# Pre-permuted storage of the three later adaLN scale rows in DRAM, with their own completion semaphore, and an earlier release of the ada tiles in the MoE prologue

A Trainium2 kernel in raw Bass, reviewed for correctness before it was run.

## The reference

~~~python
import math
import jax, jax.numpy as jnp
from jax import lax
import numpy as np
D_MODEL = 1024
BATCH = 1
SEQ = 256
DEPTH = 2
N_MIXERS = 2
N_DIFF = (DEPTH + 1) // 2
N_RET = DEPTH // 2
DA_HEADS = 8
DA_HEAD_DIM = 64
DA_V_DIM = 2 * DA_HEAD_DIM
Q_BLOCK = 128
RET_HEADS = 4
RET_DK = 256
RET_DV = 512
RET_CHUNK = 128
N_EXPERTS = 64
TOP_K = 8
N_GROUPS = 8
TOPK_GROUPS = 4
EXPERT_FF = 256
SHARED_FF = 256
ROUTED_SCALE = 2.5
DISPATCH_BLOCK = 128
EPS = 1e-6
kernel_name = "hybrid_diffattn_retnet_moe_adaln"
def rmsnorm(x, g):
    xf = x.astype(jnp.float32)
    y = xf * lax.rsqrt(jnp.mean(xf * xf, axis=-1, keepdims=True) + EPS)
    return (y * g.astype(jnp.float32)).astype(x.dtype)
def alibi_slopes(n_heads):
    return 2.0 ** (-8.0 * jnp.arange(1, n_heads + 1, dtype=jnp.float32) / n_heads)
def diff_attention(xn, w_in, w_out, lq1, lk1, lq2, lk2, subln_g, layer_idx):
    B, S, _ = xn.shape
    H, dh, dv = DA_HEADS, DA_HEAD_DIM, DA_V_DIM
    proj = xn @ w_in
    q, k, v = jnp.split(proj, [2 * H * dh, 4 * H * dh], axis=-1)
    q = q.reshape(B, S, 2 * H, dh).transpose(0, 2, 1, 3) * (dh ** -0.5)
    k = k.reshape(B, S, 2 * H, dh).transpose(0, 2, 1, 3)
    v = v.reshape(B, S, H, dv).transpose(0, 2, 1, 3)
    lam_init = 0.8 - 0.6 * math.exp(-0.3 * layer_idx)
    lam = (jnp.exp(jnp.sum(lq1.astype(jnp.float32) * lk1.astype(jnp.float32)))
           - jnp.exp(jnp.sum(lq2.astype(jnp.float32) * lk2.astype(jnp.float32))) + lam_init)
    slopes2 = jnp.repeat(alibi_slopes(H), 2)
    n_blk = S // Q_BLOCK
    q_blocks = q.reshape(B, 2 * H, n_blk, Q_BLOCK, dh).transpose(2, 0, 1, 3, 4)
    kpos = jnp.arange(S)
    def one_block(args):
        qb, b_idx = args
        qpos = b_idx * Q_BLOCK + jnp.arange(Q_BLOCK)
        dist = (qpos[:, None] - kpos[None, :]).astype(jnp.float32)
        s = jnp.einsum('bhqd,bhkd->bhqk', qb, k).astype(jnp.float32) - slopes2[:, None, None] * dist
        s = jnp.where(dist >= 0, s, -jnp.inf)
        p = jax.nn.softmax(s, axis=-1).reshape(B, H, 2, Q_BLOCK, S)
        a = p[:, :, 0] - lam * p[:, :, 1]
        return jnp.einsum('bhqk,bhkv->bhqv', a.astype(v.dtype), v)
    o = lax.map(one_block, (q_blocks, jnp.arange(n_blk)))
    o = o.transpose(1, 0, 3, 2, 4).reshape(B, S, H, dv)
    o = rmsnorm(o, subln_g) * (1.0 - lam_init)
    return o.reshape(B, S, H * dv) @ w_out
def retention(xn, w_in, w_out, gn_g):
    B, S, _ = xn.shape
    H, dk, dv, C = RET_HEADS, RET_DK, RET_DV, RET_CHUNK
    n_c = S // C
    proj = (xn @ w_in).astype(jnp.float32)
    q, k, v, g = jnp.split(proj, [H * dk, 2 * H * dk, 2 * H * dk + H * dv], axis=-1)
    q = q.reshape(B, n_c, C, H, dk).transpose(1, 0, 3, 2, 4)
    k = k.reshape(B, n_c, C, H, dk).transpose(1, 0, 3, 2, 4) * (dk ** -0.5)
    v = v.reshape(B, n_c, C, H, dv).transpose(1, 0, 3, 2, 4)
    log_g = jnp.log1p(-(2.0 ** (-5.0 - jnp.arange(H, dtype=jnp.float32))))
    idx = jnp.arange(C, dtype=jnp.float32)
    diff = idx[:, None] - idx[None, :]
    decay = jnp.where(diff >= 0, jnp.exp(log_g[:, None, None] * jnp.maximum(diff, 0.0)), 0.0)
    zeta = jnp.exp(log_g[:, None] * (C - 1 - idx))
    xi = jnp.exp(log_g[:, None] * (idx + 1))
    g_c = jnp.exp(log_g * C)
    def step(R, inp):
        qc, kc, vc = inp
        inner = jnp.einsum('bhid,bhjd->bhij', qc, kc) * decay
        o = (jnp.einsum('bhij,bhjv->bhiv', inner, vc)
             + jnp.einsum('bhid,bhdv->bhiv', qc, R) * xi[:, :, None])
        R = g_c[:, None, None] * R + jnp.einsum('bhjd,bhjv->bhdv', kc * zeta[:, :, None], vc)
        return R, o
    R0 = jnp.zeros((B, H, dk, dv), jnp.float32)
    _, o = lax.scan(step, R0, (q, k, v))
    o = o.transpose(1, 0, 3, 2, 4).reshape(B, S, H, dv)
    o = rmsnorm(o, gn_g.reshape(H, dv))
    y = jax.nn.silu(g) * o.reshape(B, S, H * dv)
    return y.astype(xn.dtype) @ w_out
def moe(xm, router_w, router_b, w1, w3, w2, s_w1, s_w3, s_w2):
    B, S, D = xm.shape
    T = B * S
    E, K, BLK = N_EXPERTS, TOP_K, DISPATCH_BLOCK
    xt = xm.reshape(T, D)
    scores = jax.nn.sigmoid((xt @ router_w).astype(jnp.float32))
    choice = scores + router_b.astype(jnp.float32)
    grp = choice.reshape(T, N_GROUPS, E // N_GROUPS)
    grp_score = lax.top_k(grp, 2)[0].sum(-1)
    _, grp_idx = lax.top_k(grp_score, TOPK_GROUPS)
    grp_mask = jax.nn.one_hot(grp_idx, N_GROUPS, dtype=jnp.float32).sum(1) > 0
    choice = jnp.where(jnp.repeat(grp_mask, E // N_GROUPS, axis=1), choice, -jnp.inf)
    _, top_idx = lax.top_k(choice, K)
    top_w = jnp.take_along_axis(scores, top_idx, axis=1)
    top_w = top_w / jnp.sum(top_w, axis=-1, keepdims=True) * ROUTED_SCALE
    A = T * K
    flat_e = top_idx.reshape(A).astype(jnp.int32)
    flat_tok = jnp.arange(A, dtype=jnp.int32) // K
    flat_w = top_w.reshape(A)
    order = jnp.argsort(flat_e)
    e_s, tok_s, w_s = flat_e[order], flat_tok[order], flat_w[order]
    counts = jnp.bincount(flat_e, length=E).astype(jnp.int32)
    starts = jnp.cumsum(counts) - counts
    pad_counts = (counts + BLK - 1) // BLK * BLK
    pad_ends = jnp.cumsum(pad_counts)
    pad_starts = pad_ends - pad_counts
    dest = pad_starts[e_s] + jnp.arange(A, dtype=jnp.int32) - starts[e_s]
    n_blocks = -(-A // BLK) + E
    P = n_blocks * BLK
    buf_tok = jnp.full((P,), T, jnp.int32).at[dest].set(tok_s)
    buf_w = jnp.zeros((P,), jnp.float32).at[dest].set(w_s)
    blk_e = jnp.minimum(jnp.searchsorted(pad_ends, jnp.arange(n_blocks, dtype=jnp.int32) * BLK,
                                         side='right'), E - 1)
    x_pad = jnp.concatenate([xt, jnp.zeros((1, D), xt.dtype)], axis=0)
    def blk_step(acc, inp):
        tok, wgt, e = inp
        xb = x_pad[tok]
        h = jax.nn.silu(xb @ w1[e]) * (xb @ w3[e])
        yb = (h @ w2[e]) * wgt[:, None].astype(xb.dtype)
        return acc.at[tok].add(yb), None
    acc0 = jnp.zeros((T + 1, D), xt.dtype)
    acc, _ = lax.scan(blk_step, acc0,
                      (buf_tok.reshape(n_blocks, BLK), buf_w.reshape(n_blocks, BLK), blk_e))
    shared = (jax.nn.silu(xt @ s_w1) * (xt @ s_w3)) @ s_w2
    return (acc[:T] + shared).reshape(B, S, D)
def setup_inputs(seed: int = 0) -> dict:
    key = jax.random.key(seed)
    ks = jax.random.split(key, 25)
    D, F, SF, E = D_MODEL, EXPERT_FF, SHARED_FF, N_EXPERTS
    nrm = lambda k, shape, s: jax.random.normal(k, shape, jnp.float32) * s
    gain = lambda k, shape: 1.0 + 0.02 * jax.random.normal(k, shape, jnp.float32)
    ret_in = 2 * RET_HEADS * RET_DK + 2 * RET_HEADS * RET_DV
    return {
        "x": nrm(ks[0], (BATCH, SEQ, D), 1.0),
        "c": nrm(ks[1], (BATCH, D), 1.0),
        "norm_mix": gain(ks[2], (DEPTH, D)),
        "norm_ffn": gain(ks[3], (DEPTH, D)),
        "ada_w": nrm(ks[4], (DEPTH, D, 6 * D), 0.5 * D ** -0.5),
        "ada_b": nrm(ks[5], (DEPTH, 6 * D), 0.02),
        "da_w_in": nrm(ks[6], (N_DIFF, D, 6 * DA_HEADS * DA_HEAD_DIM), D ** -0.5),
        "da_w_out": nrm(ks[7], (N_DIFF, DA_HEADS * DA_V_DIM, D), (DA_HEADS * DA_V_DIM) ** -0.5),
        "da_lq1": nrm(ks[8], (N_DIFF, DA_HEAD_DIM), 0.1),
        "da_lk1": nrm(ks[9], (N_DIFF, DA_HEAD_DIM), 0.1),
        "da_lq2": nrm(ks[10], (N_DIFF, DA_HEAD_DIM), 0.1),
        "da_lk2": nrm(ks[11], (N_DIFF, DA_HEAD_DIM), 0.1),
        "da_subln": gain(ks[12], (N_DIFF, DA_V_DIM)),
        "ret_w_in": nrm(ks[13], (N_RET, D, ret_in), D ** -0.5),
        "ret_w_out": nrm(ks[14], (N_RET, RET_HEADS * RET_DV, D), (RET_HEADS * RET_DV) ** -0.5),
        "ret_gn": gain(ks[15], (N_RET, RET_HEADS * RET_DV)),
        "router_w": nrm(ks[16], (DEPTH, D, E), D ** -0.5),
        "router_b": nrm(ks[17], (DEPTH, E), 0.01),
        "exp_w1": nrm(ks[18], (DEPTH, E, D, F), D ** -0.5),
        "exp_w3": nrm(ks[19], (DEPTH, E, D, F), D ** -0.5),
        "exp_w2": nrm(ks[20], (DEPTH, E, F, D), F ** -0.5),
        "sh_w1": nrm(ks[21], (DEPTH, D, SF), D ** -0.5),
        "sh_w3": nrm(ks[22], (DEPTH, D, SF), D ** -0.5),
        "sh_w2": nrm(ks[23], (DEPTH, SF, D), SF ** -0.5),
        "final_norm": gain(ks[24], (D,)),
    }
def reference(x, c, norm_mix, norm_ffn, ada_w, ada_b, da_w_in, da_w_out, da_lq1, da_lk1,
              da_lq2, da_lk2, da_subln, ret_w_in, ret_w_out, ret_gn, router_w, router_b,
              exp_w1, exp_w3, exp_w2, sh_w1, sh_w3, sh_w2, final_norm):
    for i in range(DEPTH):
        mod = jax.nn.silu(c) @ ada_w[i] + ada_b[i]
        sh_a, sc_a, g_a, sh_f, sc_f, g_f = jnp.split(mod[:, None, :], 6, axis=-1)
        h = rmsnorm(x, norm_mix[i]) * (1.0 + sc_a) + sh_a
        j = i // N_MIXERS
        if i % N_MIXERS == 0:
            y = diff_attention(h, da_w_in[j], da_w_out[j], da_lq1[j], da_lk1[j],
                               da_lq2[j], da_lk2[j], da_subln[j], i)
        else:
            y = retention(h, ret_w_in[j], ret_w_out[j], ret_gn[j])
        x = x + g_a * y
        h = rmsnorm(x, norm_ffn[i]) * (1.0 + sc_f) + sh_f
        x = x + g_f * moe(h, router_w[i], router_b[i], exp_w1[i], exp_w3[i], exp_w2[i],
                          sh_w1[i], sh_w3[i], sh_w2[i])
    return rmsnorm(x, final_norm)
_drawn_inputs = setup_inputs
def setup_inputs(seed=0):
    import zlib
    import numpy as np
    out = dict(_drawn_inputs(seed))
    spreads = {}
    factors = {'da_lk1': 4.382, 'da_lq2': 4.776, 'ret_gn': 6.727, 'final_norm': 2.847}
    for name, (base, spread) in spreads.items():
        noise = np.random.default_rng([zlib.crc32(name.encode()), seed]).standard_normal(out[name].shape)
        drawn = base * np.exp(spread * noise) if base else spread * noise
        out[name] = __import__('jax').numpy.asarray(drawn.astype(out[name].dtype))
    for name, factor in factors.items():
        out[name] = (out[name] * factor).astype(out[name].dtype)
    return out
~~~

## The kernel before

This version passed the check below.

Parts that the change does not touch are left out, as marked.

~~~python
import math
from contextlib import ExitStack
import concourse.bass as bass
from concourse import mybir
F32 = mybir.dt.float32
BF16 = mybir.dt.bfloat16
F32R = mybir.dt.float32r
I32 = mybir.dt.int32
ALU = mybir.AluOpType
ACT = mybir.ActivationFunctionType
AX_X = mybir.AxisListType.X
P = 128
EPS = 1e-6
RING = 12
TW = 2048
SLOTS = 64
DA_HEADS, DA_DH = 8, 64
RET_HEADS, RET_DK = 4, 256
GROUPS, TOPG, TOPK = 8, 4, 8
ROUTED_SCALE = 2.5
FAR = 1e30
FIRST = 65536.0
LATER = [(0, 2), (0, 3), (0, 4), (1, 0), (1, 1), (1, 3), (1, 4), (0, 5), (1, 2), (1, 5)]
BESIDE = {3: 0, 6: 1, 9: 2, 10: 3}
# ... lines 25 to 42 left out
def trunk(nc, x, c, norm_mix, norm_ffn, ada_w, ada_b, da_w_in, da_w_out, da_lq1, da_lk1, da_lq2, da_lk2,
          da_subln, ret_w_in, ret_w_out, ret_gn, router_w, router_b, exp_w1, exp_w3, exp_w2,
          sh_w1, sh_w3, sh_w2, final_norm, out):
    _, T, D = x.shape
    TC, KD = T // P, D // P
    E = router_w.shape[2]
    PAIRS = E // 2
    STEPS = PAIRS // 2
    BIG_RANKS = ((0, 2, 0), (2, 5, 8), (5, 6, 4), (6, 10, 14), (10, 11, 6), (11, STEPS, 22))
    NH = D // 512
    LAM_INIT = 0.8 - 0.6 * math.exp(-0.3 * 0)
    DEPTH = 2
    DA_ITEMS = 2 * DA_HEADS
# ... lines 56 to 59 left out
    with ExitStack() as ctx:
        def sb(name, shape, dt=F32):
            return ctx.enter_context(nc.sbuf_tensor(name, shape, dt))
        def sb2(name, width):
            with nc.sbuf_tensor(name + "_r", [P, width], F32R) as as_f32r:
                pass
            return sb(name, [P, width]), as_f32r
        def sem(name):
            return ctx.enter_context(nc.semaphore(name))
        ring, ring_r = zip(*(sb2(f"ring{i}", 2 * TW) for i in range(RING // 2)))
        X = sb("X", [P, TC, D])
# ... lines 71 to 108 left out
        banks = [ctx.enter_context(nc.psum_tensor(f"bank{i}", [P, 512], F32)) for i in range(8)]
        mod_dram = nc.dram_tensor("mod_dram", [DEPTH, 6, D], F32, kind="Internal").ap()
        mrow0 = arena[:, 6144:6656].rearrange("p (s n) -> p s n", s=2)
        brow0 = arena[:, 6912:7424].rearrange("p (s n) -> p s n", s=2)
        nrow0 = arena[:, 7424:7680].rearrange("p (s n) -> p s n", s=1)
        browA = mods[:, 2 * D:2 * D + 768].rearrange("p (s n) -> p s n", s=3)
        row5 = mods[:, 5 * D + 512:5 * D + 768].rearrange("p (s n) -> p s n", s=1)
        nrowA = mods[:, 5 * D:5 * D + 256].rearrange("p (s n) -> p s n", s=1)
        row5_1 = mods[:, 5 * D + 512:5 * D + 768].rearrange("p (s n) -> p s n", s=1)
        row2_1 = arena[:, 2048:2304].rearrange("p (s n) -> p s n", s=1)
        raw2_1 = arena[:, 2304:2560]
        browB = arena[:, 8192:9728].rearrange("p (s n) -> p s n", s=6)
        nrowB = arena[:, 9728:10240].rearrange("p (s n) -> p s n", s=2)
        lvec = arena[:, 11264:11520].rearrange("p (i n) -> p i n", i=4)
# ... lines 123 to 143 left out
        high_before_norm = arena_r[:, 10240:12288]
        scale_row = {1: arena[:, 5120:5120 + D], 2: gains[:, 4, :], 3: decay[:, :, :].rearrange("p h t -> p (h t)")}
        def high_of(key):
            kind, l, i = key
# ... lines 148 to 155 left out
        S = arena_r[:, 5120:5376]
# ... lines 157 to 176 left out
        scoreT = arena[:, 6784:7040]
        w_slot = arena[:, 10208:10209]
        shT = arena[:, 6784:7296].rearrange("p (b t) -> p b t", b=2)
        score = arena[:, 7296:7424].rearrange("p (c e) -> p c e", c=TC)
        choice = arena[:, 7424:7552].rearrange("p (c e) -> p c e", c=TC)
        masked = arena[:, 7552:7680].rearrange("p (c e) -> p c e", c=TC)
        chosen = arena[:, 7680:7808].rearrange("p (c e) -> p c e", c=TC)
        top = arena[:, 7808:7936].rearrange("p (g m) -> p g m", m=8)
        gs = arena[:, 7936:7952].rearrange("p (c g) -> p c g", c=TC)
        cmp1 = arena[:, 7952:8080].rearrange("p (c g m) -> p c g m", c=TC, g=GROUPS)
        cmp2 = arena[:, 8080:8208].rearrange("p (c g m) -> p c g m", c=TC, g=GROUPS)
        grank = arena[:, 8208:8224].rearrange("p (c g) -> p c g", c=TC)
        top8 = arena[:, 8224:8240].rearrange("p (c m) -> p c m", c=TC)
        wsum = arena[:, 8240:8242]
        winv = arena[:, 8242:8244]
        mb = arena[:, 8244:8308].bitcast(BF16).rearrange("p (c e) -> p c e", c=TC)
        rank = arena[:, 10080:10208].rearrange("p (e c) -> p e c", c=TC)
        weight = arena[:, 8436:8564].rearrange("p (c e) -> p c e", c=TC)
        count_at = arena[0:1, 8564:8628]
        cmax = arena[0:1, 8628:8660]
        npf = arena[0:1, 8660:8692]
        npass = arena[0:1, 5568:5600].bitcast(I32)
        rk = arena[:, 5672:5676]
        third = [HH[:, 0:TW], HH[:, TW:2 * TW], mods[:, 0:TW], mods[:, TW:2 * TW], arena[:, 10240:10240 + TW], arena[:, 6784:6784 + TW]]
        third_w13 = [HH[:, :], mods[:, 0:2 * TW]]
        landed = [sem(f"landed{i}") for i in range(RING)]
        third_in = [sem(f"third_in{t}") for t in range(6)]
        tiles_used = sem("tiles_used")
        c_in, consts_in, late_consts_in, x_in = sem("c_in"), sem("consts_in"), sem("late_consts_in"), sem("x_in")
        rows0_in, rowsA_in, rowsB_in = sem("rows0_in"), sem("rowsA_in"), sem("rowsB_in")
        row2_1_in, row5_1_in = sem("row2_1_in"), sem("row5_1_in")
        pool_consts, pool_step = sem("pool_consts"), sem("pool_step")
        rows_zero = sem("rows_zero")
        c_silu, cb_ready = sem("c_silu"), sem("cb_ready")
        ada_done, bank_rows_read, rows_ready, row0_ready = (
            sem(n) for n in ("ada_done", "bank_rows_read", "rows_ready", "row0_ready"))
        mod_T_in = [sem(f"mod_T_in{n}") for n in range(4)]
        w_hi, w_lo, rw_rounded, rw_split, oT_full, oT_hi, oT_split = (
            sem(n) for n in ("w_hi", "w_lo", "rw_rounded", "rw_split", "oT_full", "oT_hi", "oT_split"))
        rows0_turned, rows_stored = sem("rows0_turned"), sem("rows_stored")
        gates_in, gate1_in, last_gain = sem("gates_in"), sem("gate1_in"), sem("last_gain")
        scale_in = {n: sem(f"scale_in{n}") for n in (1, 2, 3)}
        eps_set, sumsq, root, h_ready, h_turned, hT_act, hT_dve, hT_rounded, hT_split = (
            sem(n) for n in ("eps_set", "sumsq", "root", "h_ready", "h_turned", "hT_act", "hT_dve", "hT_rounded", "hT_split"))
        def hT_count(n, k):
            return k // 2 + 1 if n == 0 else 4 + KD * (n - 1) + k + 1
        def in_bank(n, k):
            m, half = (k // 2, k % 2) if n == 0 else (k % 4, k // 4)
            return m, slice(T * half, T * half + T)
        proj_done, proj_out = sem("proj_done"), sem("proj_out")
        scored, s_ready, exp_done, a_ready, a_turned, aT_ready, pv_done, o_ready = (
            sem(n) for n in ("scored", "s_ready", "exp_done", "a_ready", "a_turned", "aT_ready", "pv_done", "o_ready"))
        o_meansq, o_root, o_normed, o_turned, oT_unused = (
            sem(n) for n in ("o_meansq", "o_root", "o_normed", "o_turned", "oT_ready"))
        o_sumsq = sem("o_sumsq")
        lam_sums, lam_exp = sem("lam_sums"), sem("lam_exp")
        decay_arg, decay_exp, decay_ready = sem("decay_arg"), sem("decay_exp"), sem("decay_ready")
        out_done, first_rows_out, x_new = sem("out_done"), sem("first_rows_out"), sem("x_new")
        part_hi, rest_ready, part_mid, parts_ready = (sem(n) for n in ("part_hi", "rest_ready", "part_mid", "parts_ready"))
        scoresT_ready, weights_ready = sem("scoresT_ready"), sem("weights_ready")
        logits_done, scores_ready, chosen_ready, ranks_done, route_ready = (
            sem(n) for n in ("logits_done", "scores_ready", "chosen_ready", "ranks_done", "route_ready"))
        at_rank_ready, experts_placed, limits_ready = (sem(n) for n in ("at_rank_ready", "experts_placed", "limits_ready"))
        sh_gate, sh_up, sh_silu, sh_ready, sh_down = (sem(n) for n in ("sh_gate", "sh_up", "sh_silu", "sh_ready", "sh_down"))
        U = [{n: sem(f"{n}{l}") for n in (
            "cols_ready", "onehot_ready", "wsel_ready", "gathered", "xg_lo", "xg_hi", "w_turned", "S_turned", "w_ready", "up_done", "silu_done",
            "eh_ready", "eh_turned", "ehT_ready", "combined", "S_ready", "down0", "down1", "y_hi", "bank0_read",
            "bank1_read")}
            for l in range(DEPTH)]
        routed_done = sem("routed_done")
        dve_step = sem("dve_step")
        written = sem("written")
        def tile_src(key):
            kind, l, i = key
            if kind == "ada":
                s, q = i // 4, i % 4
                return ada_w[l].rearrange("(p k) n -> p k n", k=KD)[:, 2 * q:2 * q + 2, s * D:(s + 1) * D]
            if kind == "mix_in":
                w, at = (da_w_in[0], MIX0[i]) if l == 0 else (ret_w_in[0], i)
                return w.rearrange("(p k) n -> p k n", k=KD)[:, :, at * 256:(at + 1) * 256]
            if kind == "mix_out":
                w = (da_w_out if l == 0 else ret_w_out)[0]
                return w[i * 256:(i + 1) * 256, :].rearrange("(b p) n -> p b n", p=P)
# ... lines 260 to 369 left out
        def _(pool):
# ... lines 371 to 387 left out
            step(nc.gpsimd.memset(upper[:, :], 1.0))
            step(nc.gpsimd.affine_select(out=upper[:, :], in_=upper[:, :], compare_op=ALU.is_gt, fill=0.0, base=0,
                                         pattern=[[1, P]], channel_multiplier=-1))
            nc.gpsimd.memset(ones[:, :], 1.0)
            nc.gpsimd.tensor_copy(ident16[:, :], ident[:, :])
            step(nc.gpsimd.iota(dist[:, :], pattern=[[-1, T]], base=T - P, channel_multiplier=1,
                                allow_small_or_imprecise_dtypes=True))
            step(nc.gpsimd.affine_select(out=dist[:, :], in_=dist[:, :], compare_op=ALU.is_ge, fill=FAR, base=T - P,
                                         pattern=[[-1, T]], channel_multiplier=1))
            nc.gpsimd.iota(slot_no[:, :], pattern=[[1, SLOTS]], base=0, channel_multiplier=0,
                           allow_small_or_imprecise_dtypes=True)
            nc.gpsimd.iota(pass_base[:, 0:4, :], pattern=[[-SLOTS, 4], [0, TC]], base=0, channel_multiplier=0,
                           allow_small_or_imprecise_dtypes=True)
            nc.gpsimd.iota(pass_base[:, 4:12, :], pattern=[[-SLOTS // 2, 8], [0, TC]], base=0, channel_multiplier=0,
                           allow_small_or_imprecise_dtypes=True)
            for first, last, rank0 in BIG_RANKS:
                nc.gpsimd.iota(rank_at[:, first:last, 0:2], pattern=[[2, last - first], [1, 2]], base=rank0, channel_multiplier=0,
                               allow_small_or_imprecise_dtypes=True)
            nc.gpsimd.iota(rank_at[:, :, 2:4], pattern=[[-2, STEPS], [1, 2]], base=E - 2, channel_multiplier=0,
                           allow_small_or_imprecise_dtypes=True)
            nc.gpsimd.iota(expert_id[:, :], pattern=[[0, 2]], base=0, channel_multiplier=1,
                           allow_small_or_imprecise_dtypes=True)
            step(nc.gpsimd.iota(key_row[:, :], pattern=[[-1, E]], base=0, channel_multiplier=0,
                                allow_small_or_imprecise_dtypes=True))
            step(nc.gpsimd.iota(key_col[:, :], pattern=[[0, 1]], base=0, channel_multiplier=-1,
                                allow_small_or_imprecise_dtypes=True))
            for e, key in enumerate((4 * FIRST, 3 * FIRST, -FIRST, -2 * FIRST, 2 * FIRST, FIRST)):
                step(nc.gpsimd.affine_select(out=key_row[:, :], in_=key_row[:, :], compare_op=ALU.not_equal, fill=key, base=-e,
                                             pattern=[[1, E]], channel_multiplier=0))
                step(nc.gpsimd.affine_select(out=key_col[:, :], in_=key_col[:, :], compare_op=ALU.not_equal, fill=key, base=-e,
                                             pattern=[[0, 1]], channel_multiplier=1))
            step(nc.gpsimd.memset(before[:, :, :], 1.0))
            step(nc.gpsimd.affine_select(out=before[:, :, :], in_=before[:, :, :], compare_op=ALU.is_gt, fill=0.0, base=0,
                                         pattern=[[1, GROUPS], [-1, GROUPS]], channel_multiplier=0))
            nc.gpsimd.memset(ret_s[:, :], 0.0).then_inc(pool_consts, 1)
            def store_rows(l, first, count, ready):
                pool.wait_ge(rows_ready, ready)
                rows = (browA if (l, first) == (0, 2) else row5 if (l, first) == (0, 5) else row2_1 if (l, first) == (1, 2)
                        else row5_1 if (l, first) == (1, 5) else browB[:, first:first + count, :])
                for q in range(4):
                    pool.dma_start(mod_dram[l, first:first + count].rearrange("s (q n) -> q s n", q=4)[q:q + 1],
                                   rows[32 * q:32 * q + 1, :, :]).then_inc(rows_stored, 16)
            def spread(l, s, done):
                pool.dma_start(gains[:, s, :], mod_dram[l, s:s + 1, :].broadcast_to([P, D])).then_inc(done, 16)
            def spread_scale(n):
                l, s = n // 2, 3 * (n % 2) + 1
                pool.dma_start(scale_row[n], mod_dram[l, s:s + 1, :].broadcast_to([P, D])).then_inc(scale_in[n], 16)
            def turn_shift(n):
                l, s = n // 2, 3 * (n % 2)
                pool.dma_start(mod_T[:, l, s, :], mod_dram[l, s].rearrange("(p k) -> p k", k=KD)).then_inc(mod_T_in[n], 16)
            for hd in range(RET_HEADS):
                nc.gpsimd.iota(decay[:, hd, :], pattern=[[1, T]], base=0, channel_multiplier=-1,
                               allow_small_or_imprecise_dtypes=True).then_inc(decay_arg, 1)
            for q in range(4):
                pool.dma_start(browB[32 * q:32 * q + 1, :, :],
                               ada_b[1:2].rearrange("a (s q n) -> q a s n", s=6, q=4)[q]).then_inc(rowsB_in, 16)
                for i, g in enumerate((norm_mix, norm_ffn)):
                    pool.dma_start(nrowB[32 * q:32 * q + 1, i, :], g[1:2, 256 * q:256 * (q + 1)]).then_inc(rowsB_in, 16)
            for i, v in enumerate((da_lq1, da_lk1, da_lq2, da_lk2)):
                pool.dma_start(lvec[:, i, :], v.broadcast_to([P, DA_DH])).then_inc(consts_in, 16)
            pool.dma_start(subg[:, :], da_subln.rearrange("a p -> p a"), allow_slow_non_contiguous=True).then_inc(consts_in, 16)
            for q in range(4):
                pool.dma_start(browA[32 * q:32 * q + 1, :, :],
                               ada_b[0:1].rearrange("a (s q n) -> q a s n", s=6, q=4)[q, :, 2:5]).then_inc(rowsA_in, 16)
                pool.dma_start(row5[32 * q:32 * q + 1, 0, :], ada_b[0:1, 5 * D + 256 * q:5 * D + 256 * (q + 1)]).then_inc(rowsA_in, 16)
                pool.dma_start(nrowA[32 * q:32 * q + 1, 0, :], norm_ffn[0:1, 256 * q:256 * (q + 1)]).then_inc(rowsA_in, 16)
            pool.wait_ge(decay_exp, RET_HEADS)
            for hd in range(RET_HEADS):
                ins = nc.gpsimd.affine_select(out=decay[:, hd, :], in_=decay[:, hd, :], compare_op=ALU.is_ge, fill=0.0,
                                              base=0, pattern=[[1, T]], channel_multiplier=-1)
            ins.then_inc(decay_ready, 1)
            for l in range(DEPTH):
                pool.dma_start(rw[:, :, E * l:E * (l + 1)], router_w[l].rearrange("(p k) e -> p k e", k=KD)).then_inc(late_consts_in, 16)
                pool.dma_start(rb[:, l, :], router_b[l:l + 1, :].broadcast_to([P, E])).then_inc(late_consts_in, 16)
            pool.dma_start(gn[:, :], ret_gn.rearrange("a (c p) -> p (a c)", p=P), allow_slow_non_contiguous=True
                           ).then_inc(late_consts_in, 16)
            store_rows(0, 2, 3, 3)
            store_rows(1, 0, 2, 5)
            store_rows(1, 3, 2, 7)
            pool.wait_ge(rows_stored, 192)
            spread(0, 2, gates_in)
            pool.wait_ge(pv_done, DA_ITEMS)
            spread_scale(1)
            for n in range(1, 4):
                turn_shift(n)
            store_rows(0, 5, 1, 8)
            pool.wait_ge(rows_stored, 256)
            spread(0, 5, gates_in)
            pool.wait_ge(x_new, 2)
            spread_scale(2)
            for l in range(DEPTH):
                u = U[l]
                if l == 1:
                    store_rows(1, 5, 1, 10)
                    pool.wait_ge(rows_stored, 384)
                    spread(1, 5, gates_in)
                pool.wait_ge(chosen_ready, l + 1)
                nc.gpsimd.iota(limits[:, :, 0, :], pattern=[[0, STEPS], [SLOTS, 7]], base=SLOTS, channel_multiplier=0,
                               allow_small_or_imprecise_dtypes=True)
                nc.gpsimd.iota(limits[:, :, 1, :], pattern=[[0, STEPS], [SLOTS // 2, 7]], base=SLOTS // 2, channel_multiplier=0,
                               allow_small_or_imprecise_dtypes=True).then_inc(limits_ready, 1)
                if l == 1:
                    pool.wait_ge(x_new, 6)
                    pool.dma_start(gains[:, 4, :], final_norm.rearrange("(a d) -> a d", a=1).broadcast_to([P, D])
                                   ).then_inc(last_gain, 16)
                pool.wait_ge(route_ready, l + 1)
                unit = pool.alloc_register(f"pool_unit{l}")
                pool.reg_mov(unit, 0)
                with pool.Fori(0, STEPS) as it:
                    for kind in range(2):
                        n = pool.value_load(npass[0:1, bass.ds(it * 2 + kind, 1)], min_val=1, max_val=(4, 8)[kind])
                        pair = [pool.value_load(expert_at[0:1, bass.ds(it * 4 + 2 * kind + j, 1)], min_val=0, max_val=E - 1)
                                for j in range(2)]
                        with pool.Fori(0, n) as i:
                            g = pool.snap(unit, min_val=0, max_val=254)
                            pool.wait_ge(u["S_turned"], g + 1)
                            pool.wait_ge(u["w_turned"], g + 1)
                            for j in range(2):
                                ins = nc.gpsimd.tensor_tensor(
                                    rk[:, TC * j:TC * j + TC], rank.rearrange("p e c -> p (e c)")[:, bass.ds(pair[j] * TC, TC)],
                                    pass_base.rearrange("p a b -> p (a b)")[:, bass.ds(i * TC + 4 * TC * kind, TC)], ALU.add)
                            ins.then_inc(u["cols_ready"], 1)
                            pool.wait_ge(u["cols_ready"], g + 1)
                            pool.reg_add(unit, unit, 1)
# ... lines 512 to 527 left out
                if l == 0:
# ... lines 529 to 534 left out
                    nc.gpsimd.tensor_tensor(row2_1[:, 0, :], raw2_1, row2_1[:, 0, :], ALU.add).then_inc(rows_ready, 1)
                    store_rows(1, 2, 1, 9)
                    pool.wait_ge(x_new, 4)
                    for q in range(4):
                        pool.dma_start(row5_1[32 * q:32 * q + 1, 0, :], ada_b[1:2, 5 * D + 256 * q:5 * D + 256 * (q + 1)]
                                       ).then_inc(row5_1_in, 16)
                    pool.wait_ge(rows_stored, 320)
                    spread(1, 2, gate1_in)
                    pool.wait_ge(s_ready, DA_ITEMS + RET_HEADS)
                    spread_scale(3)
        @block.scalar
        def _(act):
# ... lines 547 to 597 left out
                evict(0)
                round_high(0)
                evict(2)
                round_high(1)
                evict(3)
                round_high(2)
                round_high(3)
            def round_w(*key):
                if key in split:
                    arrived(act, where[key])
                    nc.scalar.copy(high_of(key), slot(where[key])).then_inc(w_hi, 1)
            norm_stats()
            for hd in range(RET_HEADS):
                log_g = math.log1p(-(2.0 ** (-5.0 - hd)))
                act.wait_ge(decay_arg, hd + 1)
                nc.scalar.activation(decay[:, hd, :], decay[:, hd, :], ACT.Exp, scale=log_g).then_inc(decay_exp, 1)
            for s in range(2):
                act.wait_ge(ada_done, s + 1)
                release(4)
            proj = [0]
            def evict_proj(dst, func=None):
                act.wait_ge(proj_done, proj[0] + 1)
                bank = proj0_bank[proj[0]] if proj[0] < 12 else proj1_bank[proj[0] - 12]
                src = bank[:, :].rearrange("p (m t) -> p m t", m=2)
                if func is None:
                    nc.scalar.copy(dst, src).then_inc(proj_out, 1)
                else:
                    nc.scalar.activation(dst, src, func).then_inc(proj_out, 1)
                proj[0] += 1
                release(1)
            def mixer_out(l, i):
                act.wait_ge(out_done, (0 if l == 0 else 4) + i + 1)
                release(1)
                round_w("mix_out", l, i + 2)
            def round_rw(l):
                act.wait_ge(late_consts_in, 16 * 5)
                act.wait_ge(rows_stored, 192)
                nc.scalar.copy(rw_hi, rw[:, :, :]).then_inc(rw_rounded, 1)
            def moe(l):
                norm_stats()
                round_w("shared", l, 1)
                evict_hT()
                release_ada(7 if l == 0 else 9)
                def part_high(tc):
                    nc.scalar.copy(parts[:, tc, 0, :], h[:, tc, :]).then_inc(part_hi, 1)
                part_high(0)
                nc.scalar.activation(lexp[:, 1:2], ident[:, 0:1], ACT.Sigmoid)
                act.wait_ge(logits_done, l + 1)
                nc.scalar.activation(scoreT, banks[5][:, 0:T], ACT.Sigmoid).then_inc(scoresT_ready, 1)
                part_high(1)
                nc.scalar.activation(lexp[:, 0:1], ident[:, 0:1], ACT.Silu)
                act.wait_ge(sh_gate, l + 1)
                nc.scalar.activation(sg, banks[0][:, :], ACT.Silu).then_inc(sh_silu, 1)
                act.wait_ge(sh_up, l + 1)
                release(2)
                for tc in range(TC):
                    act.wait_ge(rest_ready, TC * l + tc + 1)
                    nc.scalar.copy(parts[:, tc, 1, :], h[:, tc, :]).then_inc(part_mid, 1)
                act.wait_ge(sh_down, l + 1)
                release(MOE0[l] - where["shared", l, 2])
                act.wait_ge(route_ready, l + 1)
                u = U[l]
                unit = act.alloc_register(f"act_unit{l}")
                act.reg_mov(unit, 0)
                with act.Fori(0, STEPS) as it:
                    for kind in range(2):
                        n = act.value_load(npass[0:1, bass.ds(it * 2 + kind, 1)], min_val=1, max_val=(4, 8)[kind])
                        F = (256, P)[kind]
                        with act.Fori(0, n):
                            g = act.snap(unit, min_val=0, max_val=254)
                            act.wait_ge(u["gathered"], g * 2 + 1)
                            for k in range(4):
                                to, got = xg[:, k, :], banks[2][:, P * k:P * k + P]
                                if kind == 1:
                                    to = to.rearrange("p (b n) -> p b n", b=2)
                                    got = banks[2][:, P * k:P * k + SLOTS].unsqueeze(1).to_broadcast([P, 2, SLOTS])
                                ins = nc.scalar.activation(to, got, ACT.Identity, bias=mod_T[:, l, 3, k:k + 1])
                                ins.then_inc(u["xg_lo"], 1)
                            act.wait_ge(u["up_done"], g + 1)
                            nc.scalar.activation(sg[:, 0:F], banks[1][:, 0:F], ACT.Silu).then_inc(u["silu_done"], 1)
                            for b in range(2 - kind):
                                act.wait_ge(u["eh_turned"], g * 2 + 1 + kind + b)
                                nc.scalar.copy(ehT[:, b, :], banks[2 - b][:, 0:P]).then_inc(u["ehT_ready"], 1 + kind)
                            for hf in range(NH):
# ... lines 682 to 684 left out
            def evict_aT(n):
                act.wait_ge(a_turned, n + 1)
                W = P * (1 + n % 2)
# ... lines 688 to 707 left out
            def exps(n):
                W = P * (1 + n % 2)
                act.wait_ge(s_ready, n + 1)
                for m in range(2):
                    nc.scalar.activation(da_s[:, n % 2, m, 0:W], da_s[:, n % 2, m, 0:W], ACT.Exp, scale=0.125,
                                         bias=soft[:, 0, n, m:m + 1], accum_out=soft[:, 1, n, m:m + 1]).then_inc(exp_done, 1)
            def release_ada(k):
                act.wait_ge(ada_done, 2 + k + 1)
                release(4)
# ... lines 717 to 720 left out
            for part in range(3):
# ... lines 722 to 730 left out
                square_o(n)
                release_ada(part)
                evict_proj0(i + 2)
                evict_aT(n + 2)
                square_o(n + 1)
                if part == 2:
                    release_ada(3)
                evict_aT(n + 3)
                exps(n + 4)
# ... lines 740 to 744 left out
            square_o(11)
            release_ada(4)
            def evict_oT(m):
                act.wait_ge(o_turned, m + 1)
# ... lines 749 to 758 left out
            square_o(12)
            release_ada(5)
            evict_aT(14)
            square_o(13)
# ... lines 763 to 765 left out
            round_oT(0)
            release_ada(6)
            square_o(14)
            evict_oT(1)
# ... lines 770 to 791 left out
            def evict_proj1(i):
# ... lines 793 to 796 left out
                elif i < 8:
                    if i == 4:
                        act.wait_ge(rows_stored, 320)
                    evict_proj(kT[:, 2 * (i - 4):2 * (i - 4) + 2, :])
                elif i < 16:
# ... lines 802 to 855 left out
        def _(pe):
# ... lines 857 to 930 left out
            def moe(l):
# ... lines 932 to 993 left out
                def step_of(it, nth):
                    for kind in range(2):
# ... lines 996 to 1005 left out
                        W = P // len(lanes)
# ... lines 1007 to 1281 left out
            gate_end(4)
            gate_tile(5)
            gate_half(6, 0)
            ret_turn(2)
            gate_end(6)
            gate_tile(7)
            pe.wait_ge(proj_out, 35)
            pe.wait_ge(oT_full, 4 + 12)
            for i in range(2):
                mix_out(1, i, 8, ret_yT_of)
            ret_turn(3)
            for i in range(2, 8):
                mix_out(1, i, 8, ret_yT_of)
            moe(1)
        @block.vector
        def _(dve):
            steps = [0]
            def step(ins):
                ins.then_inc(dve_step, 1)
                steps[0] += 1
                dve.wait_ge(dve_step, steps[0])
            nc.vector.memset(eps[:, :], EPS).then_inc(eps_set, 1)
            dve.wait_ge(c_silu, 1)
            nc.vector.tensor_copy(cb[:, :, :], cs[:, :].unsqueeze(2).to_broadcast([P, KD, 32])).then_inc(cb_ready, 1)
            norms = [0]
            def norm_root(last=False):
                n = norms[0]
                for tc in range(TC):
                    dve.wait_ge(root, TC * n + tc + 1)
                    step(nc.vector.reciprocal(rs[:, tc:tc + 1], rs[:, tc:tc + 1]))
                    if last:
                        nc.vector.scalar_tensor_tensor(out=h[:, tc, :], in0=X[:, tc, :], scalar=rs[:, tc:tc + 1],
                                                       in1=gains[:, 4, :], op0=ALU.mult, op1=ALU.mult).then_inc(h_ready, 1)
                    elif n == 0:
                        nc.vector.tensor_scalar(h[:, tc, :].rearrange("t (k p) -> t k p", k=KD),
                                                X[:, tc, :].rearrange("t (p k) -> t k p", k=KD), rs[:, tc:tc + 1], None, ALU.mult
                                                ).then_inc(h_ready, 1)
                    else:
                        dve.wait_ge(scale_in[n], 16)
                        nc.vector.scalar_tensor_tensor(out=h[:, tc, :].rearrange("t (k p) -> t k p", k=KD),
                                                       in0=X[:, tc, :].rearrange("t (p k) -> t k p", k=KD), scalar=rs[:, tc:tc + 1],
                                                       in1=scale_row[n].rearrange("t (p k) -> t k p", k=KD),
                                                       op0=ALU.mult, op1=ALU.mult).then_inc(h_ready, 1)
                norms[0] += 1
            def low_part(*key):
                dve.wait_ge(w_hi, split.index(key) + 1)
                nc.vector.tensor_tensor(slot_r(where[key]), slot(where[key]),
                                        high_of(key), ALU.subtract).then_inc(w_lo, 1)
            def evict_hT():
                n = norms[0] - 1
                if n > 0:
                    dve.wait_ge(mod_T_in[n], 16)
                    for k in range(KD):
                        m, at = in_bank(n, k)
                        dve.wait_ge(hT_rounded, hT_count(n, k))
                        nc.vector.scalar_tensor_tensor(out=hT_lo[:, k, :], in0=banks[m][:, at], scalar=mod_T[:, n // 2, 3 * (n % 2), k:k + 1],
                                                       in1=hT_hi[:, k, :], op0=ALU.add, op1=ALU.subtract).then_inc(hT_split, 1)
                    return
                def evict(m):
                    dve.wait_ge(h_turned, m + 1)
                    for k in (2 * m, 2 * m + 1):
                        ins = nc.vector.tensor_scalar(hT_full[:, k, :], banks[m][:, in_bank(0, k)[1]],
                                                      mod_T[:, 0, 1, k:k + 1], mod_T[:, 0, 0, k:k + 1], ALU.mult, ALU.add)
                    ins.then_inc(hT_dve, 1)
                def low(m):
                    dve.wait_ge(hT_rounded, m + 1)
                    nc.vector.tensor_tensor(hT_lo[:, 2 * m:2 * m + 2, :], hT_full[:, 2 * m:2 * m + 2, :],
                                            hT_hi[:, 2 * m:2 * m + 2, :], ALU.subtract).then_inc(hT_split, 1)
                dve.wait_ge(mod_T_in[0], 1)
                evict(1)
                low_part("mix_in", 0, 0)
                for m in range(4):
                    low(m)
            def update_x(gate, parts_done):
                for n, (tc, hf, done, count) in enumerate(parts_done):
                    dve.wait_ge(done, count)
                    ins = nc.vector.tensor_tensor(h[:, tc, 512 * hf:512 * hf + 512], banks[4 + NH * tc + hf][:, :],
                                                  gains[:, gate, 512 * hf:512 * hf + 512], ALU.mult)
                    if hf == NH - 1:
                        step(ins)
                        nc.vector.tensor_tensor(X[:, tc, :], X[:, tc, :], h[:, tc, :], ALU.add).then_inc(x_new, 1)
            def split_rw(l):
                dve.wait_ge(rw_rounded, l + 1)
                nc.vector.tensor_tensor(rw_lo, rw[:, :, :], rw_hi, ALU.subtract).then_inc(rw_split, 1)
            def moe(l):
# ... lines 1367 to 1457 left out
                with dve.Fori(0, STEPS) as it:
                    for kind in range(2):
                        n = dve.value_load(npass[0:1, bass.ds(it * 2 + kind, 1)], min_val=1, max_val=(4, 8)[kind])
                        F, W = (256, P)[kind], (SLOTS, SLOTS // 2)[kind]
# ... lines 1462 to 1504 left out
            def later_rows(k):
# ... lines 1506 to 1512 left out
                if sec == 5:
                    row = (row5, row5_1)[l][:, 0, :]
                else:
                    row = browA[:, sec - 2, :] if l == 0 else browB[:, sec, :]
                dve.wait_ge(ada_done, 2 + k + 1)
                nc.vector.tensor_tensor(row, ada_bank[k][:, 0:256], row, ALU.add).then_inc(bank_rows_read, 1)
                dve.wait_ge(bank_rows_read, k + 1)
                if sec % 3 == 1:
                    gain = nrowA[:, 0, :] if l == 0 else nrowB[:, sec // 3, :]
                    nc.vector.scalar_tensor_tensor(out=row, in0=row, scalar=1.0, in1=gain,
                                                   op0=ALU.add, op1=ALU.mult).then_inc(rows_ready, 1)
                else:
# ... lines 1525 to 1533 left out
            def finish_a(n):
                W = P * (1 + n % 2)
# ... lines 1536 to 1546 left out
            def mask_scores(n):
                hd, qb = n // 2, n % 2
                W = P * (1 + qb)
# ... lines 1550 to 1696 left out
_INS = ["x", "c", "norm_mix", "norm_ffn", "ada_w", "ada_b", "da_w_in", "da_w_out", "da_lq1", "da_lk1", "da_lq2",
        "da_lk2", "da_subln", "ret_w_in", "ret_w_out", "ret_gn", "router_w", "router_b", "exp_w1", "exp_w3",
        "exp_w2", "sh_w1", "sh_w3", "sh_w2", "final_norm"]
_OUTS = [((1, 256, 1024), "float32")]
def kernel(**inputs):
# ... lines 1702 to 1707 left out
    for name in _INS:
        a = _np.ascontiguousarray(inputs[name])
        arrays[f"in_{name}_dram"] = a
        args.append(nc.dram_tensor(f"in_{name}_dram", a.shape, _mybir.dt.from_np(a.dtype), kind="ExternalInput").ap())
    for i, (shape, dtype) in enumerate(_OUTS):
        dt = _mybir.dt.from_np(_np.dtype(dtype))
        args.append(nc.dram_tensor(f"out_{i}_dram", shape, dt, kind="ExternalOutput").ap())
# ... lines 1715 to 1719 left out
~~~

## The change

The scale rows for norms 1 to 3 are written to `mod_dram` already in `(k p)` order, so that the vector engine's normalisation reads `scale_row[n]` contiguously instead of with a stride of `KD`. The remaining rows keep their natural layout and their count on `rows_stored`. The slower element-wise scale stores count on a new semaphore, `scales_stored`, which Pool waits on just before the first scale broadcast. In the MoE prologue the scalar engine hands back the ada weight slots before it evicts the turned h.

~~~diff
--- before.py
+++ after.py
@@ -214,8 +214,9 @@
         w_hi, w_lo, rw_rounded, rw_split, oT_full, oT_hi, oT_split = (
             sem(n) for n in ("w_hi", "w_lo", "rw_rounded", "rw_split", "oT_full", "oT_hi", "oT_split"))
         rows0_turned, rows_stored = sem("rows0_turned"), sem("rows_stored")
         gates_in, gate1_in, last_gain = sem("gates_in"), sem("gate1_in"), sem("last_gain")
+        scales_stored = sem("scales_stored")
         scale_in = {n: sem(f"scale_in{n}") for n in (1, 2, 3)}
         eps_set, sumsq, root, h_ready, h_turned, hT_act, hT_dve, hT_rounded, hT_split = (
             sem(n) for n in ("eps_set", "sumsq", "root", "h_ready", "h_turned", "hT_act", "hT_dve", "hT_rounded", "hT_split"))
         def hT_count(n, k):
@@ -425,9 +426,16 @@
                 rows = (browA if (l, first) == (0, 2) else row5 if (l, first) == (0, 5) else row2_1 if (l, first) == (1, 2)
                         else row5_1 if (l, first) == (1, 5) else browB[:, first:first + count, :])
                 for q in range(4):
                     pool.dma_start(mod_dram[l, first:first + count].rearrange("s (q n) -> q s n", q=4)[q:q + 1],
-                                   rows[32 * q:32 * q + 1, :, :]).then_inc(rows_stored, 16)
+                                   rows[32 * q:32 * q + 1, 0:count, :]).then_inc(rows_stored, 16)
+            def store_scale(n):
+                l, s = n // 2, 3 * (n % 2) + 1
+                row = browA[:, s - 2, :] if l == 0 else browB[:, s, :]
+                for q in range(4):
+                    pool.dma_start(mod_dram[l, s].rearrange("(k q p) -> q p k", q=4, k=KD)[q:q + 1],
+                                   row[32 * q:32 * q + 1, :].rearrange("a (p k) -> a p k", k=KD),
+                                   allow_slow_non_contiguous=True).then_inc(scales_stored, 16)
             def spread(l, s, done):
                 pool.dma_start(gains[:, s, :], mod_dram[l, s:s + 1, :].broadcast_to([P, D])).then_inc(done, 16)
             def spread_scale(n):
                 l, s = n // 2, 3 * (n % 2) + 1
@@ -460,14 +468,18 @@
                 pool.dma_start(rw[:, :, E * l:E * (l + 1)], router_w[l].rearrange("(p k) e -> p k e", k=KD)).then_inc(late_consts_in, 16)
                 pool.dma_start(rb[:, l, :], router_b[l:l + 1, :].broadcast_to([P, E])).then_inc(late_consts_in, 16)
             pool.dma_start(gn[:, :], ret_gn.rearrange("a (c p) -> p (a c)", p=P), allow_slow_non_contiguous=True
                            ).then_inc(late_consts_in, 16)
-            store_rows(0, 2, 3, 3)
-            store_rows(1, 0, 2, 5)
-            store_rows(1, 3, 2, 7)
+            store_rows(0, 2, 2, 3)
+            store_scale(1)
+            store_rows(1, 0, 1, 5)
+            store_scale(2)
+            store_rows(1, 3, 1, 7)
+            store_scale(3)
             pool.wait_ge(rows_stored, 192)
             spread(0, 2, gates_in)
             pool.wait_ge(pv_done, DA_ITEMS)
+            pool.wait_ge(scales_stored, 16 * 4 * 3)
             spread_scale(1)
             for n in range(1, 4):
                 turn_shift(n)
             store_rows(0, 5, 1, 8)
@@ -635,10 +647,10 @@
                 nc.scalar.copy(rw_hi, rw[:, :, :]).then_inc(rw_rounded, 1)
             def moe(l):
                 norm_stats()
                 round_w("shared", l, 1)
+                release_ada(7 if l == 0 else 9)
                 evict_hT()
-                release_ada(7 if l == 0 else 9)
                 def part_high(tc):
                     nc.scalar.copy(parts[:, tc, 0, :], h[:, tc, :]).then_inc(part_hi, 1)
                 part_high(0)
                 nc.scalar.activation(lexp[:, 1:2], ident[:, 0:1], ACT.Sigmoid)
@@ -1319,9 +1331,9 @@
                     else:
                         dve.wait_ge(scale_in[n], 16)
                         nc.vector.scalar_tensor_tensor(out=h[:, tc, :].rearrange("t (k p) -> t k p", k=KD),
                                                        in0=X[:, tc, :].rearrange("t (p k) -> t k p", k=KD), scalar=rs[:, tc:tc + 1],
-                                                       in1=scale_row[n].rearrange("t (p k) -> t k p", k=KD),
+                                                       in1=scale_row[n].rearrange("t (k p) -> t k p", k=KD),
                                                        op0=ALU.mult, op1=ALU.mult).then_inc(h_ready, 1)
                 norms[0] += 1
             def low_part(*key):
                 dve.wait_ge(w_hi, split.index(key) + 1)
~~~

## The check

The check is the build for the chip, then a run in the instruction-level simulator with its race detector on. The run must end, and the outputs must be finite and agree with the reference within bounds. The ways it can end:

A. it passes
B. a data race: two accesses to the same memory (SBUF, PSUM or DRAM) that nothing orders, a PSUM bank conflict among them
C. a semaphore race: a wait that different increments can meet, or an increment or clear that is not ordered with a wait and can change what the wait sees
D. deadlock or hang: instructions wait on each other for ever, whether the build finds the cycle, the simulator stops, or the run times out
E. NaN or inf turns up in an output or on the way
F. wrong values: finite, but they differ from the reference by more than the check allows
G. a read of memory that was never written or still holds another tile's data, or an access out of bounds
H. the build refuses the kernel: no space, an operand or instruction that the hardware rules do not allow, or a check of the builder such as low-precision accumulation
I. the chip stops the program with an error

## The review, before the run

**Layout.** Row quarter q holds natural index d = 256q + 8p' + k, which is (32q + p')·8 + k. The target `"(k q p) -> q p k"` with q=4, k=8 puts it at 128k + 32q + p'. That is position k·128 + p with p = 32q + p', exactly what `scale_row[n].rearrange("t (k p) -> t k p", k=KD)` reads. `in0` keeps its `(p k)` view of X, so the product is right. `turn_shift` reads only sections 0 and 3, which stay natural. The gates (sections 2 and 5) are natural too.

**Row selection.** `store_rows(0, 2, 2, 3)` now takes `browA` rows 0:2, and `store_scale(1)` takes `browA[:, 2]`, which is section 4. For layer 1, `browB` 0 and 3 go the old way and 1 and 4 go through `store_scale`. The `rows_ready` thresholds 3, 5 and 7 match `LATER`, and each is waited on before the matching scale store. The one-section rows are unaffected by `0:count`. Safe.

**Counts.** `rows_stored` still gets 3 × 4 × 16 = 192 from the first group, then 256, 320 and 384. `scales_stored` gets 3 × 4 × 16 = 192, and Pool waits for 192 before any `spread_scale`. The DRAM write-to-read order therefore holds for all three. About 153 semaphores are visible, so one more fits.

**DMA form.** Both sides are [1, 32, 8]. The strided side carries `allow_slow_non_contiguous=True`, and there are 256 elements per DMA. No build problem is apparent.

**Release move.** `release_ada(7 if l == 0 else 9)` now waits for `ada_done` before `evict_hT`. This deadlocks only if PE runs that ada block after work that needs the split hT. For n > 0, `in_bank` places the eight turned blocks in four banks × two halves, so PE can finish all transposes without ACT. An ada block before or just after the transposes is safe. PE's order is not shown, so a small doubt remains.

**Reuse of the source rows.** This place deserves the least trust. Before the change, `rows_stored >= 192` meant that every DMA read of `browA` and of `browB` sections 0, 1, 3 and 4 had finished. ACT uses that meaning in `round_rw`: `act.wait_ge(rows_stored, 192)`, then `nc.scalar.copy(rw_hi, rw[:, :, :])`. `rw` is a tensor of its own, filled under `late_consts_in`. The row wait can therefore only protect the destination, so `rw_hi` or the `rw_lo` that follows it must lie over a row buffer.

Each of these is KD × 2E = 1024 columns wide. `browB` plus `nrowB` is arena 8192:10240, exactly 2048 columns. The address of `rw_hi` is not shown. The later reload of layer 1's section 2 into `row2_1` also suggests that `browB` is overwritten in between. A 1024-wide buffer over this area can hardly miss both `browB[:, 1]` (8448:8704) and `browB[:, 4]` (9216:9472). One over the start of `browA` would cover its section 4.

Those rows are now read by DMAs that count only on `scales_stored`. The last four, from `store_scale(3)`, are issued after the last DMA that makes up the 192. The first eight are issued earlier, but the Trainium skill's page on DMA says that sharing a queue or engine does not order completion; only the full semaphore count does.

Only Pool waits on `scales_stored`. That knowledge reaches the others through `scale_in[1]`, `mod_T_in[1]` or `rows_stored` at 256. `round_rw` is not called in the shown body of ACT's `moe`, so it very likely runs for layer 0 during the mixer's tail, before any of these. The ACT write of `rw_hi` is then unordered with an SBUF read by a scale store, if `rw_hi` lies over the row that `store_scale(3)` reads. In time it is also close, since the seventh later row arrives near the end of the attention. For layer 1 the wait is long satisfied and harmless.

The third weight tiles over `mods` may have a similar weakness: if SP relied on `gates_in` through `x_new`, it is open whether that chain still covers `browA[:, 2]`.

**Never-written reads and numerics.** Every `mod_dram` element that is read is written once, and the arithmetic is unchanged.

A 0.25, B 0.60, C 0.01, D 0.06, E 0.01, F 0.03, G 0.01, H 0.02, I 0.01

Forecast: B

## The result

The version read memory that it had not written, or went out of bounds.

~~~text
RuntimeError: Attempt to read data for sbuf tensor arena (id: 24) accessed memory that's potentially conflicting with
  - arena_r (line 64, 
~~~

## The repair

A later version passed the same check. Against the failing version:

~~~diff
--- before.py
+++ after.py
@@ -638,18 +638,19 @@
                 proj[0] += 1
                 release(1)
             def mixer_out(l, i):
                 act.wait_ge(out_done, (0 if l == 0 else 4) + i + 1)
                 release(1)
                 round_w("mix_out", l, i + 2)
             def round_rw(l):
                 act.wait_ge(late_consts_in, 16 * 5)
                 act.wait_ge(rows_stored, 192)
+                act.wait_ge(scales_stored, 16 * 4 * 3)
                 nc.scalar.copy(rw_hi, rw[:, :, :]).then_inc(rw_rounded, 1)
             def moe(l):
                 norm_stats()
                 round_w("shared", l, 1)
                 release_ada(7 if l == 0 else 9)
                 evict_hT()
                 def part_high(tc):
                     nc.scalar.copy(parts[:, tc, 0, :], h[:, tc, :]).then_inc(part_hi, 1)
                 part_high(0)
~~~

## Why

The fault is a completion count that kept its value while it lost part of its meaning.

Before the change, `store_rows(0, 2, 3, 3)`, `store_rows(1, 0, 2, 5)` and `store_rows(1, 3, 2, 7)` issued 3 × 4 DMAs of 16, which makes 192. `rows_stored` at 192 meant that all seven rows had been read out of `browA` and `browB`. After the change the three calls store 2, 1 and 1 rows, still with four DMAs each, so the sum is again 192. It now covers four rows. The three scale rows leave through `store_scale`, which counts on `scales_stored`.

ACT was not told. `round_rw` still waits with `act.wait_ge(rows_stored, 192)` and then runs `nc.scalar.copy(rw_hi, rw[:, :, :])`. The router weights arrive under `late_consts_in`, so the row wait guards the destination.

The sequence in code order on Pool is `store_rows(1, 3, 1, 7)`, then `store_scale(3)`. Once the DMAs of the three `store_rows` calls have completed, the row wait lets ACT write. `store_scale(3)` is issued after all of them and waits on nothing more. Its strided DRAM side makes it slow as well. The Trainium skill's page on DMA says that a non-contiguous last dimension costs one descriptor per element, which is 256 per DMA here.

The message follows from this. `browB` is a view of `arena`, and sections 1 and 4 lie at columns 8448:8704 and 9216:9472. Line 64 is the `with nc.sbuf_tensor(name + "_r", [P, width], F32R) as as_f32r:` of `sb2`, which makes `arena_r` a second tensor on the same bytes. The simulator met a read through `arena` of bytes that had meanwhile been claimed through `arena_r`. That fits a scale row read after `rw_hi`, or the `rw_lo` that follows it, was written over it. `store_scale(1)` reads `browA`, a view of `mods`, while the message names `arena`, so it points to `store_scale(2)` or `store_scale(3)`.

The calls of `round_rw` are not printed, but the one at fault should be that for layer 0. Pool waits for all of `scales_stored` before `spread_scale(1)`, and the vector engine waits on `scale_in[1]` in norm 1. Whatever ACT does after it has taken norm 1's turned h is covered by that chain.

The repair adds one line, `act.wait_ge(scales_stored, 16 * 4 * 3)`. That is 192 again, the sum of all twelve scale DMAs, and only the full sum shows that every one has finished. It restores what the old wait meant, so it is a cure and does not merely quiet the checker.

The permuted layout, the contiguous `in1`, the `0:count` slice and the earlier `release_ada` are all unchanged in the version that passed. None of them needed mending.

The evidence leaves some things open. The printed message is cut off and names no instruction. The addresses of `rw_hi` and `rw_lo` are not printed, so the overlap of either with `browB` is inferred from the message and the repair, and which of the two writes came first over the row is not known. The message alone does not settle which of the two scale stores was caught. `store_scale(3)` is the likelier, being last. Whether the race detector would also have reported the pair is not shown.

## On a chip

It would do harm on a chip when the copy wins: the DMA would store rounded router weights, or their remainders, as part of a layer-1 scale row, and the outputs would be wrong with nothing in the printed code to notice it; when the DMA wins, the result is right. That no order exists rests on the printed code, the message and the repair, and that only a DMA's full semaphore count shows its completion rests on the skill's DMA page. Which side would win on a chip is not shown.

## The review in hindsight

The review named the cause and chose another letter. It found `round_rw`, saw that 192 on `rows_stored` no longer covers the scale rows, gave the columns of `browB[:, 1]` and `browB[:, 4]`, and deduced that the layer 0 call is the exposed one. The deciding step was its remark that "The row wait can therefore only protect the destination".

The slip came in turning this into an outcome: "The ACT write of `rw_hi` is then unordered with an SBUF read by a scale store". It took for granted that an unordered pair is reported as a race, and gave G 0.01. The message shows that the two sides use different tensors on the same bytes, and the printed code made that likely. `sb2` builds an `_r` twin at line 64, and `arena` and `arena_r` are sliced over the same range. In this run a read through one handle of bytes claimed through the other was refused at the read. The review itself said the events are close in time, and so had reason to reckon with the write coming first.

Its further doubt about the weight tiles over `mods` is not settled: the repair adds no wait there and passed, but its new wait on ACT may order those tiles too.

## What to carry to other kernels

When some DMAs move from one semaphore to another, list every wait on the old semaphore on every engine and ask which buffers each wait protected. An unchanged total, 192 here before and after, can hide that the wait now covers fewer transfers. A wait that seems unrelated to an instruction's input often guards the reuse of its destination. Where the two sides use aliased tensors of different dtype, such an ordering fault can surface as a refused read and not as a reported race.
